# A change to a kernel

A Trainium2 kernel in raw Bass. Each change is traced through the code before it is run; then its result is given, and at the end why.

## The inputs

From the reference program:

~~~python
D_MODEL = 1024
BATCH = 1
SEQ = 256
DEPTH = 1
DEC_BATCH = 8
DEC_SEQ = 8
PAST_LEN = 2048
PAGE_SIZE = 128
D_CONV = D_MODEL // 2
CONV_WIDTH = 3
D_POOL = D_MODEL // 2
POOL_WINDOWS = (2, 4, 8, 16)
N_POOL_GROUPS = len(POOL_WINDOWS)
POOL_GROUP = D_POOL // N_POOL_GROUPS
POOL_HIST = max(POOL_WINDOWS) - 1
D_IN_PROJ = 3 * D_CONV + D_POOL + 2 * D_MODEL
SPLITS = [D_CONV, 2 * D_CONV, 3 * D_CONV, 3 * D_CONV + D_POOL, 3 * D_CONV + D_POOL + D_MODEL]
N_EXPERTS = 32
TOP_K = 4
D_EXPERT = D_MODEL
SWIGLU_LIMIT = 7.0
SWIGLU_ALPHA = 1.702
MOE_BLOCK = 128
LN_EPS = 1e-5
DEEPNORM_ALPHA = (2 * DEPTH) ** 0.25
DEEPNORM_BETA = (8 * DEPTH) ** -0.25
kernel_name = "hybrid_conv_pool_moe_decode_step"
_drawn_inputs = setup_inputs
def setup_inputs(seed: int = 0) -> dict:
    key = jax.random.key(seed)
    ks = jax.random.split(key, 26)
    def nrm(k, shape, scale):
        return jax.random.normal(k, shape, jnp.float32) * scale
    L, D, E, F = DEPTH, D_MODEL, N_EXPERTS, D_EXPERT
    return {
        "x_prompt": nrm(ks[0], (BATCH, SEQ, D), 1.0),
        "x_sample": nrm(ks[1], (DEC_BATCH, DEC_SEQ, D), 1.0),
        "c_prompt": nrm(ks[2], (BATCH, D), 1.0),
        "c_sample": nrm(ks[3], (DEC_BATCH, D), 1.0),
        "state_conv": nrm(ks[4], (L, DEC_BATCH, CONV_WIDTH - 1, D_CONV), 1.0),
        "state_pool": nrm(ks[5], (L, DEC_BATCH, POOL_HIST, D_POOL), 1.0),
        "w_ada": nrm(ks[6], (L, D, 6 * D), 0.5 * D ** -0.5),
        "b_ada": nrm(ks[7], (L, 6 * D), 0.02),
        "w_in": nrm(ks[8], (L, D, D_IN_PROJ), D ** -0.5),
        "conv_w": nrm(ks[9], (L, CONV_WIDTH, D_CONV), CONV_WIDTH ** -0.5),
        "w_out_a": nrm(ks[10], (L, D_CONV, D), D_CONV ** -0.5),
        "w_pool": nrm(ks[11], (L, N_POOL_GROUPS, POOL_GROUP, POOL_GROUP), POOL_GROUP ** -0.5),
        "ls_pool": 1.0 + nrm(ks[12], (L, D_POOL), 0.02),
        "w_out_b": nrm(ks[13], (L, D_POOL, D), D_POOL ** -0.5),
        "w_o": nrm(ks[14], (L, D, D), DEEPNORM_BETA * D ** -0.5),
        "ln1_g": 1.0 + nrm(ks[15], (L, D), 0.02),
        "ln1_b": nrm(ks[16], (L, D), 0.02),
        "w_router": nrm(ks[17], (L, D, E), D ** -0.5),
        "b_router": nrm(ks[18], (L, E), 0.01),
        "w_up": nrm(ks[19], (L, E, D, 2 * F), D ** -0.5),
        "b_up": nrm(ks[20], (L, E, 2 * F), 0.02),
        "w_down": nrm(ks[21], (L, E, F, D), DEEPNORM_BETA * F ** -0.5),
        "b_down": nrm(ks[22], (L, E, D), 0.02),
        "ln2_g": 1.0 + nrm(ks[23], (L, D), 0.02),
        "ln2_b": nrm(ks[24], (L, D), 0.02),
    }
def setup_inputs(seed=0):
    import zlib
    import numpy as np
    out = dict(_drawn_inputs(seed))
    spreads = {}
    factors = {'ls_pool': 33.834,
     'b_router': 26.016,
     'b_up': 26.596,
     'b_down': 42.538,
     'ln2_g': 24.454,
     'ln2_b': 23.958,
     'ln1_g': 2.679,
     'state_conv': 4.571,
     'ln1_b': 5.989}
    for name, (base, spread) in spreads.items():
        noise = np.random.default_rng([zlib.crc32(name.encode()), seed]).standard_normal(out[name].shape)
        drawn = base * np.exp(spread * noise) if base else spread * noise
        out[name] = __import__('jax').numpy.asarray(drawn.astype(out[name].dtype))
    for name, factor in factors.items():
        out[name] = (out[name] * factor).astype(out[name].dtype)
    return out
~~~

## The kernel

This version passes the check below. Parts that the changes do not touch are left out, as marked.

~~~python
from contextlib import ExitStack
import numpy as np
import concourse.bass as bass
from concourse import mybir
F32R = mybir.dt.float32r
F32 = mybir.dt.float32
BF16 = mybir.dt.bfloat16
I32 = mybir.dt.int32
U32 = mybir.dt.uint32
ALU = mybir.AluOpType
ACT = mybir.ActivationFunctionType
AX_X = mybir.AxisListType.X
P = 128
D = 1024
DC = 512
KC = D // P
NP_TOK = 256
NSEQ, TSEQ = 8, 8
NS_TOK = NSEQ * TSEQ
NT = NP_TOK + NS_TOK
ROWS = (P, P, NS_TOK)
NC_ROWS = 1 + NSEQ
HIST_C, HIST_P = 2, 15
# ... lines 24 to 26 left out
SLOTS = 64
MAXR = -(-NT // SLOTS)
NROUND = 64
# ... lines 30 to 40 stand in the diff
CH = 4096
UP_CHUNKS, DOWN_CHUNKS = 4, 4
EXPERT_CHUNKS = UP_CHUNKS + DOWN_CHUNKS
# ... lines 44 to 47 left out
O_N = (22, 23)
FRONT_SLOT = (0, 1, 2, 3, 4, 5, 0, 1, 4, 1, 5, 1, 0, 1, 4, 1, 5, 1, 0, 1, 4, 1, 2, 3)
HIGH_SLOT = (2, 3)
# ... lines 51 to 62 stand in the diff
FRONT = (
    [(name, n % 8) for n, name in enumerate(EARLY)]
    + [("ada1", 7), ("ada2", 7)]
    + [(name, (n + 6) % 7) for n, name in enumerate(PROJ)]
    + [(name, n % 8) for n, name in enumerate(LATE)]
# ... lines 68 to 82 left out
def program(nc, a, o):
    ctx = ExitStack()
    with ctx:
        def sb(name, shape, dt=F32):
            return ctx.enter_context(nc.sbuf_tensor(name, shape, dt))
        def sem(name):
            return ctx.enter_context(nc.semaphore(name))
        start = -(-nc.sbuf_base // 32) * 32
        ring = sb("ring", [P, RING, CH])
        front = sb("front", [P, 18720])
        hx = sb("hx", [P, 3, D])
        parts_home = sb("parts_home", [P, 4 * D])
        const = sb("const", [P, C_N])
# ... lines 96 to 100 left out
        def region(t, at, *shape):
            n = int(np.prod(shape))
            v = t[:, at:at + n]
            if len(shape) == 2:
                return v.rearrange("p (a b) -> p a b", a=shape[0])
            if len(shape) == 3:
                return v.rearrange("p (a b c) -> p a b c", a=shape[0], b=shape[1])
            return v
        ident = const[:, C_ID:C_ID + P]
        iota = const[:, C_IOTA:C_IOTA + NT]
        rank_of_slot = const[:, C_IOTA + 1:C_IOTA + 1 + NT]
        const16 = const[:, C_BF:C_N].bitcast(BF16)
        tri = const16[:, BF_TRI:BF_TRI + P]
        tri_twice = const16[:, BF_TRI2:BF_TRI2 + P]
        ones = const16[:, BF_ONE:BF_ONE + P]
        tri_incl = const16[:, BF_TRI1:BF_TRI1 + E]
# ... lines 117 to 123 stand in the diff
        u_high = nc.alloc_sbuf_tensor_at("u_high", [P, KC, NT], F32R, offset=start + 4 * (RING * CH + 18720))
        b_T = region(front, 2560, 4, NT)
        c_T = region(front, 3840, 4, NT)
        z_p = region(front, 5120, 4, HIST_C + NP_TOK)
        z_s = region(front, 6152, 4, NSEQ, HIST_C + TSEQ)
        pool_p = region(front, 6472, 4, HIST_P + NP_TOK)
        pool_s = region(front, 7556, 4, NSEQ, HIST_P + TSEQ)
        diff_T = region(front, 8292, 4, NT)
# ... lines 132 to 135 left out
        sum_p = region(front, 17252, 2, HIST_P + NP_TOK)
        sum_s = region(front, 17800, 2, NSEQ, HIST_P + TSEQ)
        keep_s = region(front, 18168, 4, NSEQ, HIST_C)
        keep_ps = region(front, 18232, 4, NSEQ, HIST_P)
        c_rows = region(front, 12132, D)
        chan_rows = region(front, 13156, P)
        conv_hist = region(front, 10852, DC)
        pool_hist = region(front, 11364, DC)
        mod = region(parts_home, 0, 3, 512)
        b_ada_rows = region(parts_home, 1536, 3, 512)
        v_parts = parts_home.bitcast(BF16).rearrange("p (i d) -> p i d", i=8)
        out_rows = region(parts_home, 0, 3, D)
        tail_rows = region(front, 0, 4 * D)
# ... lines 149 to 155 stand in the diff
        b_up_parts = region(front, 5120, D).bitcast(BF16)
        v_T = region(front, 8292, KC, NT)
        hot = region(front, 6144, NT)
        S_first = region(front, 7952, 3, SLOTS)
        S = region(front, 6472, 3 * SLOTS // 2).bitcast(BF16).rearrange("p (t s) -> p t s", t=3)
        x_rows = region(front, 7048, 512)
        up_sel = region(front, 7560, SLOTS).bitcast(BF16)
# ... lines 163 to 168 left out
        x_T = region(front, 10852, 4, P)
# ... lines 170 to 179 left out
        w_pool = region(small, 160, 4, P)
        w_router = region(small, 160, KC, E)
        b_router = region(small, 672 - 256, E)
        mod_T = region(front, 17252 - 0, 4, P)
# ... lines 184 to 205 left out
        chunk_landed = [sem(f"chunk_landed{s}") for s in range(RING)]
        chunk_used = [sem(f"chunk_used{s}") for s in range(RING)]
# ... lines 208 to 213 stand in the diff
        bada_landed = sem("bada_landed")
        pool_w_landed = sem("pool_w_landed")
        router_landed = sem("router_landed")
        norm1_landed = sem("norm1_landed")
        tail_landed = sem("tail_landed")
        bias_landed = sem("bias_landed")
        mod_stored = sem("mod_stored")
# ... lines 221 to 224 left out
        diff_ready = sem("diff_ready")
# ... lines 226 to 229 left out
        keep_ready = sem("keep_ready")
# ... lines 231 to 300 left out
        LAST_PROJ = f"proj{4 * IN_ORDER[7] + 3}"
        def wait_full(eng, name):
            b, n = front_place(name)
            eng.wait_ge(bank_full[b], n + 1)
            return bank[b]
        def wait_read(eng, name):
            b, n = front_place(name)
            eng.wait_ge(bank_free[b], n + 1)
        @block.sync
        def _(sp):
            w_ada = a["w_ada"][0].rearrange("(k p) n -> p k n", p=P)
            w_in = a["w_in"][0].rearrange("(k p) n -> p k n", p=P)
            def front_chunk(n, src, shape):
                s = front_slot(n)
                if n in O_N:
                    wait_chunk_read(sp, IN_N[6 + O_N.index(n)])
                if len(in_slot(n)) > 1:
                    wait_chunk_read(sp, in_slot(n)[-2])
                dst = ring[:, s, :].rearrange("p (a b) -> p a b", a=shape[0])
                sp.dma_start(dst, src).then_inc(chunk_landed[s], 16)
            def ada_chunk(third, i):
                front_chunk(ADA_N[third][i], w_ada[:, 2 * i:2 * i + 2, third * 2048:(third + 1) * 2048], (2, 2048))
# ... lines 323 to 325 left out
            def x_rows_in():
                sp.dma_start(hx[:, 0:2, :], a["x_prompt"][0].rearrange("(t p) d -> p t d", p=P)).then_inc(x_landed, 16)
                sp.dma_start(hx[0:NS_TOK, 2, :], a["x_sample"].rearrange("s t d -> (s t) d")).then_inc(x_landed, 16)
            def store_mod(n):
                wait_read(sp, f"ada{n}")
# ... lines 331 to 337 stand in the diff
            sp.dma_start(chan_rows[12:16, :], a["ls_pool"][0].rearrange("(b i) -> b i", i=P)).then_inc(rows_landed, 16)
            x_rows_in()
# ... lines 340 to 350 stand in the diff
            for i in (3, 4, 5):
                in_chunk(i)
                ada_chunk(1, i - 2)
            in_chunk(6)
            ada_chunk(2, 0)
            store_mod(1)
            in_chunk(7)
            ada_chunk(2, 1)
            front_chunk(OUTA_N, a["w_out_a"][0].rearrange("(k p) n -> p k n", p=P), (4, D))
            ada_chunk(2, 2)
            front_chunk(OUTB_N, a["w_out_b"][0].rearrange("(k p) n -> p k n", p=P), (4, D))
            ada_chunk(2, 3)
# ... lines 363 to 373 stand in the diff
                for s in range(NSEQ):
                    sp.dma_start(ring[TSEQ * s:TSEQ * (s + 1), ROW_SLOT[1], lo:hi],
                                 mod_rows[1 + s, at:to].partition_broadcast(TSEQ)).then_inc(sample_landed, 16)
# ... lines 377 to 386 stand in the diff
                else:
                    src = a["w_down"][0].rearrange("e (m p b) n -> p e m (b n)", m=DOWN_CHUNKS, p=P)[:, e, c - UP_CHUNKS]
                sp.dma_start(expert_chunk_at(c), src).then_inc(expert_landed[c], 16)
            for c in range(EXPERT_CHUNKS):
                s = EXPERT_SLOT[c if c < UP_CHUNKS else UP_CHUNKS + (c - UP_CHUNKS) // 2]
                if s in ROW_SLOT:
                    sp.wait_ge(v_ready, 3)
                else:
                    wait_chunk_read(sp, last_in_slot(s))
                expert_chunk(c, 0)
            sp.wait_ge(table_ready, 1)
            ends_with = {UP_CHUNKS - 1: B_UP[1], EXPERT_CHUNKS - 1: B_DOWN}
            with sp.Fori(1, E) as e:
                rounds_done = sp.value_load(table[0:1, bass.ds(e + 127, 1)], min_val=1, max_val=52)
                for c in range(EXPERT_CHUNKS):
                    if c in ends_with:
                        sp.wait_ge(bank_full[ends_with[c]], rounds_done + front_uses(ends_with[c]))
                    else:
                        sp.wait_ge(expert_used[c], rounds_done)
                    expert_chunk(c, e)
        @block.gpsimd
        def _(pool):
            pool.dma_start(w_pool, a["w_pool"][0].rearrange("g c d -> c g d")).then_inc(pool_w_landed, 16)
# ... lines 410 to 420 left out
            for dst, n, i in rows:
                pool.dma_start(dst, state_rows[0:n, i, :]).then_inc(out_stored, 16)
# ... lines 423 to 425 left out
            wait_full(pool, "state_ps")
# ... lines 427 to 429 left out
            done = [0]
            def part(ins):
                done[0] += 1
                ins.then_inc(parts_step, 1)
                pool.wait_ge(parts_step, done[0])
# ... lines 435 to 481 left out
            pool.wait_ge(tail_landed, 16 * (3 + NSEQ))
# ... lines 483 to 504 left out
        def _(pe):
            mm = nc.tensor.matmul
            def take(name):
                b, n = front_place(name)
                if n:
                    pe.wait_ge(bank_free[b], n)
                return bank[b]
            def done(name, ins):
                ins.then_inc(bank_full[front_place(name)[0]], 1)
# ... lines 514 to 517 left out
            pe.wait_ge(const_landed, 16)
            pe.wait_ge(rows_landed, 64)
            ps = take("c_T")
            for k in range(KC):
                last = nc.tensor.transpose(ps[:, k * NC_ROWS:(k + 1) * NC_ROWS], c_rows[0:NC_ROWS, k * P:(k + 1) * P],
                                           ident[0:NC_ROWS, 0:NC_ROWS])
            done("c_T", last)
            ps = take("chan_T")
            done("chan_T", nc.tensor.transpose(ps[:, 0:16], chan_rows[0:16, :], ident[0:16, 0:16]))
            def ada(third, i):
                ps = take(f"ada{third}") if i == 0 else bank[front_place(f"ada{third}")[0]]
                if i == 0:
                    n = 5 if third == 0 else 4
                    mm(ps[:, :], mod_sel[0:n, :], b_ada_rows[0:n, third, :], start=True, stop=False)
                w = chunk(ADA_N[third][i]).rearrange("p (a b) -> p a b", a=2)
                for kk in range(2):
                    k = 2 * i + kk
                    for q in range(4):
                        last = mm(ps[32 * q:32 * q + NC_ROWS, :], sc_T[:, k, :], w[:, kk, q * 512:(q + 1) * 512],
                                  start=False, stop=k == KC - 1)
                if i < 3:
                    last.then_inc(chunk_used[front_slot(ADA_N[third][i])], 1)
                else:
                    done(f"ada{third}", last)
            pe.wait_ge(x_landed, 32)
            for k in range(KC):
                ps = take(f"x_T{k}")
                for t in range(3):
# ... lines 546 to 566 stand in the diff
                for k in range(KC):
                    pe.wait_ge(u_prompt_ready, k + 1)
                    pe.wait_ge(u_sample_ready, k + 1)
                    for j in range(4):
                        last = mm(blocks[j][:, 0:NT], w[:, k, j * P:(j + 1) * P], u_T[:, k, :], start=k == 0, stop=k == KC - 1)
                        if k == KC - 1:
                            done(f"proj{4 * m4 + j}", last)
                    if k < KC - 1:
                        last.then_inc(u_read, 1)
            def proj(i, m4):
                low = ring_parts[:, front_slot(IN_N[i]), :].rearrange("p (k m) -> p k m", k=KC)
                high = ring_parts[:, HIGH_SLOT[i % 2], :].rearrange("p (k m) -> p k m", k=KC)
                blocks = [take(f"proj{4 * m4 + j}") for j in range(4)]
                def pass_over(j, w, u, k, start=False, stop=False):
                    return mm(blocks[j][:, 0:NT], w[:, k, j * P:(j + 1) * P], u[:, k, :], start=start, stop=stop)
# ... lines 582 to 593 left out
                for j in range(4):
                    for k in range(KC):
                        if j == 0 and k % 2 == 0:
# ... lines 597 to 622 stand in the diff
                    for k in range(4):
                        last = mm(ps[:, 0:NT], w[:, k, m * P:(m + 1) * P], y[:, k, :], start=k == 0, stop=k == 3)
                    done(f"{name}{m}", last)
            pe.wait_ge(conv_ready, 4)
            out("out_a", chunk(OUTA_N).rearrange("p (k m) -> p k m", k=4), y_in_T, range(8))
            for g in range(4):
                wait_read(pe, f"pool{g}")
            out("out_b", chunk(OUTB_N).rearrange("p (k m) -> p k m", k=4), yg_T, range(8))
            wo = [chunk(n).rearrange("p (k m) -> p k m", k=4) for n in O_N]
            def o_prompt(t):
                for h in range(2):
                    ps = take(f"o{t}{h}")
                    for k in range(KC):
                        if t == 0 and h == 0:
                            wait_read(pe, f"out_b{k}")
                        last = mm(ps[:, :], ga_T[:, k, t * P:(t + 1) * P], wo[k // 4][:, k % 4, h * 512:(h + 1) * 512],
# ... lines 639 to 641 left out
                    done(f"o{t}{h}", last)
            o_prompt(0)
            ps = take("o2")
# ... lines 645 to 659 left out
            def logits(t):
                ps = take(f"logits{t}")
                for k in range(KC):
                    if k % 4 == 0:
                        wait_read(pe, f"v_T{t}{k // 4}")
                    last = mm(ps[0:ROWS[t], 0:E], v_T[:, k, t * P:t * P + ROWS[t]], w_router[:, k, :],
                              start=k == 0, stop=k == KC - 1)
                done(f"logits{t}", last)
# ... lines 668 to 671 left out
            def gather(n, x_rows_read):
# ... lines 673 to 675 left out
                for i, (t, at, r) in enumerate(GATHER):
                    for h in range(2):
                        last = mm(bank[B_X][64 * h:64 * h + 64, :], S[0:r, t, :], v_parts[0:r, at, h * 512:(h + 1) * 512],
                                  start=i == 0, stop=i == len(GATHER) - 1)
                last.then_inc(bank_full[B_X], 1)
            def x_transposes(n, xT_read=None):
                pe.wait_ge(x_rows_ready, n + 1)
                if xT_read is not None:
                    pe.wait_ge(xT_ready, xT_read)
                for q in range(4):
# ... lines 686 to 691 stand in the diff
                for i in range(t + 1):
                    lhs = ones if i < t else tri if t < 2 else tri_twice
                    last = mm(ps[:, t * E:(t + 1) * E], lhs[0:ROWS[i], :], mask[0:ROWS[i], i, :], start=i == 0, stop=i == t)
            done("rank", last)
            ps = take("counts")
            for t in range(3):
                last = mm(ps[0:E, 0:1], mask[0:ROWS[t], t, :], ones[0:ROWS[t], 0:1], start=t == 0, stop=t == 2)
            done("counts", last)
            def route_transposes(name, i):
                ps = take(name)
                for t in range(3):
                    r = ROWS[t]
                    last = nc.tensor.transpose(ps[:, t * P:t * P + r], route_rows[0:r, i, t, :], ident[0:r, 0:r])
                done(name, last)
            pe.wait_ge(rounds_ready, 1)
            ps = take("bounds")
            done("bounds", mm(ps[0:E, 0:1], tri_incl[0:E, :], rounds[0:E, :], start=True, stop=True))
# ... lines 709 to 711 left out
            ps = take("table")
            mm(ps[0:1, 0:NROUND], ones[0:E, 0:1], passed[0:E, :], start=True, stop=True)
            mm(ps[0:1, NROUND:2 * NROUND], rounds[0:E, :], passed[0:E, :], start=True, stop=True)
            done("table", mm(ps[0:1, 2 * NROUND:2 * NROUND + E], rounds[0:E, :], tri_incl[0:E, :], start=True, stop=True))
# ... lines 716 to 807 left out
        def _(act):
            AF = nc.scalar.activation
            def free(name, ins):
                ins.then_inc(bank_free[front_place(name)[0]], 1)
            ps = wait_full(act, "c_T")
            AF(sg_c, ps[:, 0:KC * NC_ROWS].rearrange("p (k b) -> p k b", k=KC), ACT.Sigmoid).then_inc(c_sig_ready, 1)
            def high_of_u(k):
                act.wait_ge(u_prompt_ready, k + 1)
                act.wait_ge(u_sample_ready, k + 1)
                AF(u_high[:, k, :], u_T[:, k, :], ACT.Copy).then_inc(u_high_ready, 1)
            def split_high(i):
# ... lines 819 to 823 left out
                for q in range(4):
                    part = slice(q * 1024, (q + 1) * 1024)
                    AF(ring_parts[:, HIGH_SLOT[i % 2], part], ring[:, s, part], ACT.Copy).then_inc(w_high_ready, 1)
            for k in range(KC):
                ps = wait_full(act, f"x_T{k}")
                free(f"x_T{k}", AF(u_T[:, k, :], ps[:, 0:NT], ACT.Copy))
            wait_read(act, "mod_T")
            for k in range(KC):
                q, blk = divmod(k, 4)
                wait_read(act, f"x_T{k}")
                AF(u_T[:, k, 0:NP_TOK], u_T[:, k, 0:NP_TOK], ACT.Identity, bias=mod_T[:, blk, 32 * q:32 * q + 1],
                   scale=mod_T[:, blk, 32 * q + 64:32 * q + 65]).then_inc(u_prompt_ready, 1)
            for k in range(KC):
                high_of_u(k)
            def mod_copy(third):
                ps = wait_full(act, f"ada{third}")
                free(f"ada{third}", AF(mod[:, third, :], ps[:, :], ACT.Copy))
            split_high(1)
            for i, m4 in enumerate(IN_ORDER):
                for m in range(4 * m4, 4 * m4 + 4):
                    ps = wait_full(act, f"proj{m}")
                    if m4 == 0:
                        free(f"proj{m}", AF(b_T[:, m, :], ps[:, 0:NT], ACT.Copy))
                    elif m4 == 1:
                        free(f"proj{m}", AF(c_T[:, m - 4, :], ps[:, 0:NT], ACT.Copy))
                    elif m4 >= 4:
                        dst = ga_T if m < 24 else gb_T
                        free(f"proj{m}", AF(dst[:, (m - 16) % 8, :], ps[:, 0:NT], ACT.Sigmoid))
                if i + 2 < 8:
# ... lines 853 to 861 stand in the diff
                act.wait_ge(var_ready, n + 1)
                AF(rstd[0:r, :], aggr[0:r, 1:2], ACT.Sqrt).then_inc(sqrt_ready, 1)
# ... lines 864 to 867 left out
            def vT_copy(t):
                r = ROWS[t]
                for half in range(2):
                    ps = wait_full(act, f"v_T{t}{half}")[:, :].rearrange("p (k t) -> p k t", k=4)
                    free(f"v_T{t}{half}", AF(v_T[:, 4 * half:4 * half + 4, t * P:t * P + r], ps[:, :, 0:r], ACT.Copy))
            def part_of_v(t, q):
# ... lines 874 to 878 left out
                if (t, q) == (2, 1):
                    AF(v_parts[NS_TOK:P, PART_AT[t][0], :], V[0:r, t, :], ACT.Copy)
                AF(v_parts[0:r, PART_AT[t][q], :], V[0:r, t, :], ACT.Copy).then_inc(v_part_ready, 1)
# ... lines 882 to 885 left out
            AF(ln_rows[0:NS_TOK, 512:], ps[64:P, :], ACT.Copy).then_inc(o2_moved, 1)
# ... lines 887 to 895 left out
            act.wait_ge(mod_stored, 16 * 8)
            for t, q in PARTS[:3]:
                part_of_v(t, q)
            def x_copy(n):
                act.wait_ge(bank_full[B_X], front_uses(B_X) + n + 1)
                AF(x_rows[:, :], bank[B_X][:, :], ACT.Copy).then_inc(x_rows_ready, 1)
            def xT_copy(n):
                act.wait_ge(bank_full[B_XT], front_uses(B_XT) + 2 * n + 1)
                AF(x_T[:, :, :], bank[B_XT][:, :].rearrange("p (q s) -> p q s", q=4), ACT.Copy).then_inc(xT_ready, 1)
            def route_copy(name, i):
                ps = wait_full(act, name)
                free(name, AF(route_T[:, i, :], ps[:, 0:NT], ACT.Copy))
            act.wait_ge(b_down_landed, 64)
            AF(O_high[:, :], b_down_raw[:, :], ACT.Copy).then_inc(O_high_ready, 1)
            ps = wait_full(act, "gate_T")
            act.wait_ge(cleared, 1)
            AF(onehot_T[:, 0:NT], ps[:, 0:NT], ACT.Copy).then_inc(gate_high_ready, 1)
# ... lines 913 to 920 left out
            with act.Fori(0, G) as g:
# ... lines 922 to 925 left out
                act.wait_ge(bank_full[B_T], front_uses(B_T) + 2 * g + 2)
                AF(act_T[:, :, :], bank[B_T][:, :].rearrange("p (q s) -> p q s", q=4), ACT.Copy).then_inc(actT_ready, 1)
# ... lines 928 to 933 stand in the diff
            norm_row(3, out_rows[:, 0, :])
            root(4, P)
# ... lines 936 to 938 left out
        def _(dve):
# ... lines 940 to 950 left out
            def free(name, ins):
                b, n = front_place(name)
                signal(ins, bank_free[b], n + 1)
            TS, TT, STT = v.tensor_scalar, v.tensor_tensor, v.scalar_tensor_tensor
            signal(v.memset(b_ada_rows[0:32, 0, :], 1.0), ones_ready, 1)
            step(v.memset(z_p[:, :, 0:HIST_C], 0.0))
            step(v.memset(pool_p[:, :, 0:HIST_P], 0.0))
            dve.wait_ge(c_sig_ready, 1)
            ps = wait_full(dve, "c_T")
# ... lines 960 to 969 stand in the diff
            free("mod_T", v.tensor_copy(mod_T, ps[:, :].rearrange("p (b r) -> p b r", b=4)))
            by_seq = lambda t: t.rearrange("p (s t) -> p s t", s=NSEQ)
            wide = lambda t: t[:, 1:NC_ROWS].unsqueeze(2).to_broadcast([P, NSEQ, TSEQ])
            for k in range(KC):
                q, blk = divmod(k, 4)
                sh, sc = mod_T[:, blk, 32 * q:32 * q + NC_ROWS], mod_T[:, blk, 32 * q + 64:32 * q + 64 + NC_ROWS]
# ... lines 976 to 981 stand in the diff
                    dve.wait_ge(u_read, k + 1)
                else:
                    wait_full(dve, f"proj{4 * IN_ORDER[0] + 3}")
                signal(TT(u_low[:, k, :], u_T[:, k, :], u_high[:, k, :].bitcast(F32), ALU.subtract), u_low_ready, k + 1)
            for b in range(4):
                ps = wait_full(dve, f"proj{8 + b}")
                wait_read(dve, f"proj{4 + b}")
                step(TT(z_p[:, b, HIST_C:], ps[:, 0:NP_TOK], c_T[:, b, 0:NP_TOK], ALU.mult))
                free(f"proj{8 + b}", TT(z_s[:, b, :, HIST_C:], by_seq(ps[:, NP_TOK:NT]), by_seq(c_T[:, b, NP_TOK:]), ALU.mult))
            for b in range(4):
                ps = wait_full(dve, f"proj{12 + b}")
                step(v.tensor_copy(pool_p[:, b, HIST_P:], ps[:, 0:NP_TOK]))
# ... lines 994 to 999 stand in the diff
                while reach < w:
                    dp, ds_ = sum_p[:, n % 2, :], sum_s[:, n % 2, :, :]
                    lo = 2 * reach - 1
                    step(TT(dp[:, lo:], src_p[:, lo:], src_p[:, lo - reach:HIST_P + NP_TOK - reach], ALU.add))
                    step(TT(ds_[:, :, lo:], src_s[:, :, lo:], src_s[:, :, lo - reach:HIST_P + TSEQ - reach], ALU.add))
                    src_p, src_s = dp, ds_
                    reach, n = 2 * reach, n + 1
                step(STT(diff_T[:, g, 0:NP_TOK], src_p[:, HIST_P:], 1.0 / w, pool_p[:, g, HIST_P:], ALU.mult, ALU.subtract))
                step(TT(diff_T[:, g, 0:HIST_P], src_p[:, HIST_P:2 * HIST_P], inv_count[:, g, :], ALU.mult))
                step(TT(diff_T[:, g, 0:HIST_P], diff_T[:, g, 0:HIST_P], pool_p[:, g, HIST_P:2 * HIST_P], ALU.subtract))
                signal(STT(by_seq(diff_T[:, g, NP_TOK:]), src_s[:, :, HIST_P:], 1.0 / w, pool_s[:, g, :, HIST_P:],
                           ALU.mult, ALU.subtract), diff_ready, g + 1)
            for b in range(4):
                wait_read(dve, f"proj{b}")
                yp, ys = y_in_T[:, b, 0:NP_TOK], by_seq(y_in_T[:, b, NP_TOK:])
                tap = lambda j: chan[:, 4 * j + b:4 * j + b + 1]
                step(TS(yp, z_p[:, b, 0:NP_TOK], tap(0), None, ALU.mult))
                step(TS(ys, z_s[:, b, :, 0:TSEQ], tap(0), None, ALU.mult))
                for j in (1, 2):
                    step(STT(yp, z_p[:, b, j:j + NP_TOK], tap(j), yp, ALU.mult, ALU.add))
                    step(STT(ys, z_s[:, b, :, j:j + TSEQ], tap(j), ys, ALU.mult, ALU.add))
                signal(TT(y_in_T[:, b, :], y_in_T[:, b, :], b_T[:, b, :], ALU.mult), conv_ready, b + 1)
            for g in range(4):
                ps = wait_full(dve, f"pool{g}")
                free(f"pool{g}", TS(yg_T[:, g, :], ps[:, 0:NT], chan[:, 12 + g:13 + g], None, ALU.mult))
            rows_of = lambda t: ring[0:ROWS[t], ROW_SLOT[t // 2], 0:3 * D].rearrange("p (i d) -> p i d", i=3)
            def gain_and_offset(i):
                dve.wait_ge(scale2_landed[i], (16, 16 * NSEQ)[i])
                vec, r = rows_of(2 * i), (P, NS_TOK)[i]
                tmp = ab_rows[0:r, :]
# ... lines 1030 to 1043 stand in the diff
                free(f"out_b{m}", TT(ga_T[:, m, :], ga_T[:, m, :], gb_T[:, m, :], ALU.add))
            normed = [0]
            def normalise(r, meanwhile=lambda: None):
# ... lines 1047 to 1056 left out
            def residual(t, h):
                r, half = ROWS[t], slice(h * 512, (h + 1) * 512)
                gate1, gated_o = rows_of(t)[:, 0, half], ln_rows[0:r, half]
                if t < 2:
                    ps = wait_full(dve, f"o{t}{h}")
                    free(f"o{t}{h}", TT(gated_o, ps[0:r, :], gate1, ALU.mult))
                elif h == 0:
                    ps = wait_full(dve, "o2")
                    free("o2", TT(gated_o, ps[0:r, :], gate1, ALU.mult))
# ... lines 1066 to 1070 left out
            def v_rows(t):
                i, r, vec = TILE_ORDER.index(t), ROWS[t], rows_of(t)
                row = V[0:r, t, :]
                normalise(r, meanwhile=lambda: step(STT(row, hx[0:r, t, :], aggr[0:r, 0:1], vec[:, 2, :], ALU.subtract, ALU.mult)))
# ... lines 1075 to 1081 stand in the diff
            residual(2, 1)
            v_rows(2)
# ... lines 1084 to 1087 left out
            for t in TILE_ORDER:
                r = ROWS[t]
                ps = wait_full(dve, f"logits{t}")
                free(f"logits{t}", TT(L[0:r, t, :], ps[0:r, 0:E], b_router[0:r, :], ALU.add))
# ... lines 1092 to 1203 left out
            dve.wait_ge(tail_landed, 16 * (3 + NSEQ))
# ... lines 1205 to 1228 left out
INPUTS = ["x_prompt", "x_sample", "c_prompt", "c_sample", "state_conv", "state_pool", "w_ada", "b_ada", "w_in",
          "conv_w", "w_out_a", "w_pool", "ls_pool", "w_out_b", "w_o", "ln1_g", "ln1_b", "w_router", "b_router",
          "w_up", "b_up", "w_down", "b_down", "ln2_g", "ln2_b"]
OUTPUTS = {"y_p": (1, NP_TOK, D), "y_s": (NSEQ, TSEQ, D), "conv_p": (1, 1, HIST_C, DC), "pool_p": (1, 1, HIST_P, DC),
           "conv_s": (1, NSEQ, HIST_C, DC), "pool_s": (1, NSEQ, HIST_P, DC)}
def constants():
    c = np.zeros((P, C_N), np.float32)
    c[:, C_ID:C_ID + P] = np.eye(P)
    c[:, C_ONE] = 1.0
    c[:, C_IOTA:C_IOTA + NT + 1] = np.arange(NT + 1)
    for g, w in enumerate(WINDOWS):
# ... lines 1240 to 1246 stand in the diff
        c[4, C_MOD + 32 * q:C_MOD + 32 * q + NC_ROWS] = 1.0
    h = np.zeros((P, BF_N), np.uint16)
    bf16_one = 0x3F80
    h[:, BF_TRI:BF_TRI + P] = np.triu(np.ones((P, P)), 1) * bf16_one
    h[:, BF_TRI2:BF_TRI2 + P] = np.tile(h[:, BF_TRI:BF_TRI + NS_TOK], 2)
    h[:, BF_ONE:BF_ONE + P] = bf16_one
    h[:, BF_TRI1:BF_TRI1 + E] = np.triu(np.ones((P, E))) * bf16_one
    c[:, C_BF:] = h.view(np.float32)
    return c
def kernel(**inputs):
# ... lines 1257 to 1259 left out
    arrays = {f"in_{n}": np.ascontiguousarray(inputs[n]) for n in INPUTS}
    arrays["in_const"] = constants()
    a = {n: nc.dram_tensor(f"in_{n}", arrays[f"in_{n}"].shape, F32, kind="ExternalInput").ap() for n in INPUTS + ["const"]}
# ... lines 1263 to 1266 left out
~~~

## The check

Each version is built for the chip and then run in the instruction-level simulator with its race detector on. The run must end, and the outputs must be finite and agree with the reference within bounds. A version can fail by a data race, a semaphore race, a deadlock, NaN or inf, wrong values, a read of memory that it has not written, or a refusal by the build. The simulator fills memory that was never written with NaN and refuses most reads of bytes that still belong to an earlier tile. The race detector takes semaphore waits and drains, with what follows from them, as order. Queue order serves between TensorE's matmuls and transposes, except in the row-tile case below; on another engine it does not order a compute instruction's write after an earlier compute instruction's read, whatever the distance. It also counts as data races, when nothing orders them, two engines on one PSUM bank and 32-partition quadrant, reads included; two matmuls from different row tiles of one tiling mode into one bank and quadrant; and two Pool instructions in which different Q7 cores both read or both write the same 16 partitions, the cores being counted from each operand's start partition. A wait on an engine's compute instruction covers its earlier compute instructions. Most reads of SBUF or PSUM bytes last written under another tensor's name are refused, padding included.

## Change 1, to the kernel above

~~~diff
--- before.py
+++ after.py
@@ -30,11 +30,10 @@
 LIMIT, SWISH = 7.0, 1.702
 EPS = 1e-5
 ALPHA = 2.0 ** 0.25
-C_ID, C_ONE, C_IOTA, C_INV = 0, 128, 129, 450
+C_ID, C_MOD, C_ONE, C_IOTA, C_INV = 0, 128, 256, 257, 578
 C_SEL = C_INV + 4 * HIST_P
 C_SLOT = C_SEL + E
-C_MOD = C_SLOT + 4 * SLOTS + 1
-C_BF = C_MOD + P
+C_BF = C_SLOT + 4 * SLOTS + 1
 BF_TRI, BF_TRI2, BF_ONE, BF_TRI1, BF_N = 0, 128, 256, 384, 416
 C_N = C_BF + BF_N // 2
 RING = 6
@@ -51,12 +50,12 @@
 ROW_SLOT = (5, 1)
 EXPERT_SLOT = (0, 4, 2, 3, 5, 1)
 IN_ORDER = (1, 2, 0, 3, 4, 5, 6, 7)
-EARLY = ["c_T", "chan_T"] + [f"x_T{k}" for k in range(KC)] + ["conv_hist_T", "pool_hist_T", "ada0", "mod_T"]
+EARLY = ["c_T", "chan_T"] + [f"x_T{k}" for k in range(KC)] + ["ada0", "conv_hist_T", "mod_T", "pool_hist_T"]
+STATES = ("state_cp", "state_cs", "state_pp", "state_ps")
 PROJ = [f"proj{4 * m4 + j}" for m4 in IN_ORDER for j in range(4)]
+PROJ[28:28] = [f"pool{g}" for g in range(4)] + list(STATES)
 LATE = (
-    [f"pool{g}" for g in range(4)]
-    + ["state_cp", "state_cs", "state_pp", "state_ps"]
-    + [f"out_a{m}" for m in range(8)] + [f"out_b{m}" for m in range(8)]
+    [f"out_a{m}" for m in range(8)] + [f"out_b{m}" for m in range(8)]
     + ["o00", "o01", "o2", "o10", "o11", "v_T00", "v_T01", "logits0", "v_T20", "v_T21", "logits2", "v_T10", "v_T11",
        "logits1", "rank", "counts", "bounds", "table", "rank_T", "gate_T"]
 )
@@ -117,7 +116,7 @@
         sel3 = const[:, C_SEL:C_SEL + E]
         mod_sel = const[:, C_MOD:C_MOD + P]
         inv_count = region(const, C_INV, 4, HIST_P)
-        slot_of_row = const[:, C_SLOT:C_MOD]
+        slot_of_row = const[:, C_SLOT:C_BF]
         u_T = region(front, 0, KC, NT)
         ring_parts = nc.alloc_sbuf_tensor_at("ring_parts", [P, RING, CH], F32R, offset=start)
         u_low = nc.alloc_sbuf_tensor_at("u_low", [P, KC, NT], F32R, offset=start + 4 * RING * CH)
@@ -149,7 +148,7 @@
         sg_c = region(small, 0, KC, NC_ROWS)
         sc_T = region(small, 72, KC, NC_ROWS)
         chan = region(small, 144, 16)
-        state_rows = region(front, 0, 4, DC)
+        state_rows = region(parts_home, 2048, 4, DC)
         V = region(front, 0, 3, D)
         b_up_rows = region(front, 3072, 2 * D)
         norm1_rows = region(front, 3072, 2, D)
@@ -208,6 +207,7 @@
         expert_landed = [sem(f"expert_landed{c}") for c in range(EXPERT_CHUNKS)]
         expert_used = [sem(f"expert_used{c}") for c in range(EXPERT_CHUNKS)]
         const_landed = sem("const_landed")
+        tables_landed = sem("tables_landed")
         rows_landed = sem("rows_landed")
         x_landed = sem("x_landed")
         hist_landed = sem("hist_landed")
@@ -331,7 +331,7 @@
                 for q in range(4):
                     sp.dma_start(mod_rows[:, n * 2048 + q * 512:n * 2048 + (q + 1) * 512],
                                  mod[32 * q:32 * q + NC_ROWS, n, :]).then_inc(mod_stored, 16)
-            sp.dma_start(const[:, :], a["const"]).then_inc(const_landed, 16)
+            sp.dma_start(const[:, 0:C_ONE], a["const"][:, 0:C_ONE]).then_inc(const_landed, 16)
             sp.dma_start(c_rows[0:1, :], a["c_prompt"]).then_inc(rows_landed, 16)
             sp.dma_start(c_rows[1:NC_ROWS, :], a["c_sample"]).then_inc(rows_landed, 16)
             sp.dma_start(chan_rows[0:12, :], a["conv_w"][0].rearrange("j (b i) -> (j b) i", i=P)).then_inc(rows_landed, 16)
@@ -340,11 +340,12 @@
             ada_chunk(0, 0)
             sp.wait_ge(ones_ready, 1)
             sp.dma_start(b_ada_rows[0:4, :, :], a["b_ada"][0].rearrange("(n q m) -> q n m", n=3, q=4)).then_inc(bada_landed, 16)
+            for i in (1, 2, 3):
+                ada_chunk(0, i)
             sp.dma_start(conv_hist[0:NSEQ * HIST_C, :], a["state_conv"][0].rearrange("s t d -> (s t) d")).then_inc(hist_landed, 16)
             sp.dma_start(pool_hist[0:NSEQ * HIST_P, :], a["state_pool"][0].rearrange("s t d -> (s t) d")).then_inc(hist_landed, 16)
-            for i in (1, 2, 3):
-                ada_chunk(0, i)
             in_chunk(0)
+            sp.dma_start(const[:, C_ONE:], a["const"][:, C_ONE:]).then_inc(tables_landed, 16)
             in_chunk(1)
             in_chunk(2)
             ada_chunk(1, 0)
@@ -363,11 +364,9 @@
             def o_chunk(i):
                 front_chunk(O_N[i], a["w_o"][0, i * 512:(i + 1) * 512, :].rearrange("(k p) n -> p k n", p=P), (4, D))
             o_chunk(0)
-            wait_full(sp, LAST_PROJ)
-            x_rows_in()
             for r in ROW_SLOT:
                 wait_chunk_read(sp, last_in_slot(r))
-            sp.wait_ge(mod_stored, 16 * 4)
+            store_mod(2)
             def mod_for_tokens(at, to, prompt_landed, sample_landed):
                 lo, hi = at - 2 * D, to - 2 * D
                 sp.dma_start(ring[:, ROW_SLOT[0], lo:hi], mod_rows[0, at:to].partition_broadcast(P)).then_inc(prompt_landed, 16)
@@ -377,10 +376,11 @@
             sp.dma_start(ring[:, ROW_SLOT[0], 3 * D:], a["ln1_g"][0].partition_broadcast(P)).then_inc(norm1_landed, 16)
             sp.dma_start(ring[:, ROW_SLOT[1], 3 * D:], a["ln1_b"][0].partition_broadcast(P)).then_inc(norm1_landed, 16)
             mod_for_tokens(2 * D, 4 * D, norm1_landed, norm1_landed)
-            o_chunk(1)
-            store_mod(2)
             sp.wait_ge(mod_stored, 16 * 8)
             mod_for_tokens(4 * D, 5 * D, scale2_landed[0], scale2_landed[1])
+            wait_full(sp, LAST_PROJ)
+            x_rows_in()
+            o_chunk(1)
             def expert_chunk(c, e):
                 if c < UP_CHUNKS:
                     src = a["w_up"][0].rearrange("e (k p b) m -> p e k (b m)", k=UP_CHUNKS, p=P)[:, e, c]
@@ -546,21 +546,23 @@
                     r = ROWS[t]
                     last = nc.tensor.transpose(ps[:, t * P:t * P + r], hx[0:r, t, k * P:(k + 1) * P], ident[0:r, 0:r])
                 done(f"x_T{k}", last)
+            wait_read(pe, "c_T")
+            pe.wait_ge(bada_landed, 16)
+            for i in range(4):
+                ada(0, i)
             pe.wait_ge(hist_landed, 32)
-            for name, src, r in (("conv_hist_T", conv_hist, 16), ("pool_hist_T", pool_hist, 120)):
+            def hist(name, src, r):
                 ps = take(name)
                 for blk in range(4):
                     last = nc.tensor.transpose(ps[:, blk * r:(blk + 1) * r], src[0:r, blk * P:(blk + 1) * P], ident[0:r, 0:r])
                 done(name, last)
-            wait_read(pe, "c_T")
-            pe.wait_ge(bada_landed, 16)
-            for i in range(4):
-                ada(0, i)
+            hist("conv_hist_T", conv_hist, 16)
             wait_read(pe, "ada0")
             ps = take("mod_T")
             for blk in range(4):
                 last = nc.tensor.transpose(ps[:, blk * P:(blk + 1) * P], mod[:, 0, blk * P:(blk + 1) * P], ident)
             done("mod_T", last)
+            hist("pool_hist_T", pool_hist, 120)
             def proj_plain(m4):
                 w = chunk(IN_N[0]).rearrange("p (k m) -> p k m", k=KC)
                 blocks = [take(f"proj{4 * m4 + j}") for j in range(4)]
@@ -597,26 +599,29 @@
                             pe.wait_ge(w_low_ready, 4 * (i - 1) + k // 2 + 1)
                         last = pass_over(j, low, u_high, k, stop=k == KC - 1)
                     done(f"proj{4 * m4 + j}", last)
+            def pool_and_states():
+                pe.wait_ge(pool_w_landed, 16)
+                for g in range(4):
+                    pe.wait_ge(diff_ready, g + 1)
+                    ps = take(f"pool{g}")
+                    done(f"pool{g}", mm(ps[:, 0:NT], w_pool[:, g, :], diff_T[:, g, :], start=True, stop=True))
+                pe.wait_ge(keep_ready, 2)
+                pieces = (("state_cp", 2, lambda b: z_p[:, b, NP_TOK:]),
+                          ("state_cs", 16, lambda b: keep_s[:, b, :, :].rearrange("p s t -> p (s t)")),
+                          ("state_pp", 15, lambda b: pool_p[:, b, NP_TOK:]),
+                          ("state_ps", 120, lambda b: keep_ps[:, b, :, :].rearrange("p s t -> p (s t)")))
+                for name, r, piece in pieces:
+                    ps = take(name)
+                    for b in range(4):
+                        last = nc.tensor.transpose(ps[0:r, b * P:(b + 1) * P], piece(b), ident)
+                    done(name, last)
             proj_plain(IN_ORDER[0])
             ada(1, 0)
             for i in range(1, 8):
                 proj(i, IN_ORDER[i])
                 ada(*divmod(i + 4, 4))
-            pe.wait_ge(pool_w_landed, 16)
-            for g in range(4):
-                pe.wait_ge(diff_ready, g + 1)
-                ps = take(f"pool{g}")
-                done(f"pool{g}", mm(ps[:, 0:NT], w_pool[:, g, :], diff_T[:, g, :], start=True, stop=True))
-            pe.wait_ge(keep_ready, 2)
-            pieces = (("state_cp", 2, lambda b: z_p[:, b, NP_TOK:]),
-                      ("state_cs", 16, lambda b: keep_s[:, b, :, :].rearrange("p s t -> p (s t)")),
-                      ("state_pp", 15, lambda b: pool_p[:, b, NP_TOK:]),
-                      ("state_ps", 120, lambda b: keep_ps[:, b, :, :].rearrange("p s t -> p (s t)")))
-            for name, r, piece in pieces:
-                ps = take(name)
-                for b in range(4):
-                    last = nc.tensor.transpose(ps[0:r, b * P:(b + 1) * P], piece(b), ident)
-                done(name, last)
+                if i == 6:
+                    pool_and_states()
             def out(name, w, y, ms):
                 for m in ms:
                     ps = take(f"{name}{m}")
@@ -686,6 +691,7 @@
                     last = nc.tensor.transpose(bank[B_XT][:, q * P:(q + 1) * P],
                                                x_rows.rearrange("r (k p b) -> r k b p", k=2, b=2)[:, q // 2, q % 2, :], ident)
                 last.then_inc(bank_full[B_XT], 1)
+            pe.wait_ge(tables_landed, 16)
             pe.wait_ge(mask_ready, 1)
             ps = take("rank")
             for t in range(3):
@@ -853,9 +859,10 @@
                     split_high(i + 2)
                 if i in (3, 7):
                     mod_copy(i // 4 + 1)
-            for i, (name, r) in enumerate((("state_cp", 2), ("state_cs", 16), ("state_pp", 15), ("state_ps", 120))):
-                ps = wait_full(act, name)
-                free(name, AF(state_rows[0:r, i, :], ps[0:r, :], ACT.Copy))
+                if i == 6:
+                    for n, (name, r) in enumerate(zip(STATES, (2, 16, 15, 120))):
+                        ps = wait_full(act, name)
+                        free(name, AF(state_rows[0:r, n, :], ps[0:r, :], ACT.Copy))
             def root(n, r):
                 if n:
                     act.wait_ge(row_normed, n)
@@ -928,6 +935,7 @@
                 xT_copy(g + 1)
                 act.wait_ge(bank_full[B_DOWN], g + front_uses(B_DOWN) + 1)
                 AF(O_high[:, :], bank[B_DOWN][:, :], ACT.Copy).then_inc(O_high_ready, 1)
+            act.wait_ge(tables_landed, 16)
             AF(rstd, const[:, C_ONE:C_ONE + 1], ACT.Sqrt).then_inc(sqrt_table, 1)
             act.wait_ge(sqrt_table, 1)
             root(3, P)
@@ -960,10 +968,6 @@
             free("c_T", TT(sc_T, ps[:, 0:KC * NC_ROWS].rearrange("p (k b) -> p k b", k=KC), sg_c, ALU.mult))
             ps = wait_full(dve, "chan_T")
             free("chan_T", v.tensor_copy(chan, ps[:, 0:16]))
-            ps = wait_full(dve, "conv_hist_T")
-            free("conv_hist_T", v.tensor_copy(z_s[:, :, :, 0:HIST_C], ps[:, 0:64].rearrange("p (b s t) -> p b s t", b=4, s=NSEQ)))
-            ps = wait_full(dve, "pool_hist_T")
-            free("pool_hist_T", v.tensor_copy(pool_s[:, :, :, 0:HIST_P], ps[:, 0:480].rearrange("p (b s t) -> p b s t", b=4, s=NSEQ)))
             ps = wait_full(dve, "ada0")
             free("ada0", v.tensor_copy(mod[:, 0, :], ps[:, :]))
             ps = wait_full(dve, "mod_T")
@@ -976,6 +980,10 @@
                 wait_read(dve, f"x_T{k}")
                 step(TT(by_seq(u_T[:, k, NP_TOK:]), by_seq(u_T[:, k, NP_TOK:]), wide(sc), ALU.mult))
                 signal(TT(by_seq(u_T[:, k, NP_TOK:]), by_seq(u_T[:, k, NP_TOK:]), wide(sh), ALU.add), u_sample_ready, k + 1)
+            ps = wait_full(dve, "conv_hist_T")
+            free("conv_hist_T", v.tensor_copy(z_s[:, :, :, 0:HIST_C], ps[:, 0:64].rearrange("p (b s t) -> p b s t", b=4, s=NSEQ)))
+            ps = wait_full(dve, "pool_hist_T")
+            free("pool_hist_T", v.tensor_copy(pool_s[:, :, :, 0:HIST_P], ps[:, 0:480].rearrange("p (b s t) -> p b s t", b=4, s=NSEQ)))
             for k in range(KC):
                 dve.wait_ge(u_high_ready, k + 1)
                 if k < KC - 1:
@@ -994,6 +1002,7 @@
                 free(f"proj{12 + b}", v.tensor_copy(pool_s[:, b, :, HIST_P:], by_seq(ps[:, NP_TOK:NT])))
             signal(v.tensor_copy(keep_s, z_s[:, :, :, TSEQ:]), keep_ready, 1)
             signal(v.tensor_copy(keep_ps, pool_s[:, :, :, TSEQ:]), keep_ready, 2)
+            dve.wait_ge(tables_landed, 16)
             for g, w in enumerate(WINDOWS):
                 src_p, src_s = pool_p[:, g, :], pool_s[:, g, :, :]
                 reach, n = 1, 0
@@ -1030,14 +1039,11 @@
                 step(STT(tmp, vec[:, 2, :], 1.0, ring[0:r, ROW_SLOT[1], 3 * D:], ALU.add, ALU.mult))
                 step(TT(vec[:, 1, :], vec[:, 1, :], tmp, ALU.add))
                 step(STT(vec[:, 2, :], vec[:, 2, :], 1.0, ring[0:r, ROW_SLOT[0], 3 * D:], ALU.add, ALU.mult))
-            dve.wait_ge(norm1_landed, 16 * (3 + NSEQ))
             for m in range(KC):
                 ps = wait_full(dve, f"out_a{m}")
                 wait_read(dve, f"proj{16 + m}")
                 free(f"out_a{m}", TT(ga_T[:, m, :], ga_T[:, m, :], ps[:, 0:NT], ALU.mult))
             for m in range(KC):
-                if m in (2, 5):
-                    gain_and_offset(m // 4)
                 ps = wait_full(dve, f"out_b{m}")
                 wait_read(dve, f"proj{24 + m}")
                 step(TT(gb_T[:, m, :], gb_T[:, m, :], ps[:, 0:NT], ALU.mult))
@@ -1075,7 +1081,10 @@
                 signal(STT(row, row, rstd[0:r, :], vec[:, 1, :], ALU.mult, ALU.add), v_ready, i + 1)
             dve.wait_ge(x_landed, 64)
             dve.wait_ge(out_stored, 64)
+            dve.wait_ge(norm1_landed, 16 * (3 + NSEQ))
+            gain_and_offset(0)
             residual(0, 0)
+            gain_and_offset(1)
             residual(0, 1)
             v_rows(0)
             residual(2, 0)
@@ -1240,7 +1249,7 @@
         c[:, C_INV + g * HIST_P:C_INV + (g + 1) * HIST_P] = 1.0 / np.minimum(w, np.arange(HIST_P) + 1)
     for q in range(3):
         c[32 * q:32 * q + E, C_SEL:C_SEL + E] = np.eye(E)
-    c[:, C_SLOT:C_MOD] = np.arange(P)[:, None] % SLOTS + 1 + np.arange(4 * SLOTS + 1)[None, :]
+    c[:, C_SLOT:C_BF] = np.arange(P)[:, None] % SLOTS + 1 + np.arange(4 * SLOTS + 1)[None, :]
     for q in range(4):
         c[q, C_MOD + 32 * q:C_MOD + 32 * q + NC_ROWS] = 1.0
     for q in (2, 3):
~~~

### Trace

1. Hunks in diff order.
- Constants: `C_MOD` moves to column 128, and `C_ONE`, `C_IOTA`, `C_INV` shift up; `slot_of_row` ends at `C_BF`.
- `EARLY` is reordered; `PROJ` gains pool and state names at index 28; `LATE` loses them. PSUM banks move.
- `state_rows` moves from `front` 0 to `parts_home` 2048.
- New semaphore `tables_landed`; the const load is split in two.
- SP: history loads go after the ada chunks. `sp.wait_ge(mod_stored, 16 * 4)` becomes `store_mod(2)`; `x_rows_in()` and `o_chunk(1)` go later.
- PE: `ada(0, i)` precedes the history transposes; `pool_and_states()` runs after i == 6; a wait on `tables_landed` before rank.
- ACT: state copies run at i == 6; a wait on `tables_landed` near the tail.
- DVE: history copies come after the u_sample loop; a wait on `tables_landed` before the windows; `gain_and_offset` moves next to `residual(0, …)`.
- `constants()`: the slot table ends at `C_BF`.

2. Constant columns. Ident is 0..127, mod_sel 128..255, one 256, iota 257..577 (321 values). `C_INV` = 578, `C_SEL` = 578 + 60 = 638, `C_SLOT` = 638 + 32 = 670, `C_BF` = 670 + 257 = 927. The old sum was 799 + 128 = 927 too. `rank_of_slot` ends at 258 + 320 = 578. No overlap, and `C_N` is unchanged.

3. Does anything read the late half of const too early? Early PE work reads `ident` and `mod_sel`, both below 256 and covered by `const_landed`. DVE reads `inv_count` after its `tables_landed` wait. PE waits before `tri`, ACT before `C_ONE` at the tail. Pool's uses are largely left out. DVE passes `tables_landed` before `diff_ready`, PE needs that before `pool{g}` and then state_ps, so whatever follows Pool's `wait_full(pool, "state_ps")` inherits the order.

4. Early banks. c_T 0, chan_T 1, x_T0..5 in 2..7, x_T6 0, x_T7 1, ada0 2, conv_hist_T 3, mod_T 4, pool_hist_T 5. PE takes them in that order: ada(0), `hist("conv_hist_T"…)`, mod_T, `hist("pool_hist_T"…)`. The first projections take 6, 0, 1, 2, whose last readers were x_T4, x_T6, x_T7, ada0, none needing later PE work. proj(1) takes 3, 4, 5, 6: bank 3 needs the DVE copy of conv_hist_T, which follows the u_sample loop. That loop needs only x_T and mod_T. No cycle.

5. Middle banks. Index 28 gives (28 + 6) % 7 = 6: pool0 6, pool1 0, pool2 1, pool3 2, state_cp 3, state_cs 4, state_pp 5, state_ps 6. The last four projections are at 36..39, banks 0..3. IN_ORDER entries 0..6 fill 28 names, so insertion after i == 6 matches PE's order. state_ps needs pool0 freed. DVE frees it after the conv loop, which needs proj0..3 (i = 2) and c_T products (i = 1). Banks 0, 1, 2 for proj(7) need pool1..3 freed by DVE, and bank 3 needs state_cp freed by ACT at i == 6. ACT reaches that after proj24..27, already done. No deadlock. Bank 7 holds x_T5, ada1, ada2, then out_a7 in order.

6. Does `state_rows` at 2048 trample bias rows? `b_ada_rows` is 1536..3071; third 1 is 2048..2559 and third 2 is 2560..3071. `state_rows` i = 0 covers 2048..2559, i = 1 covers 2560..3071. The bias of third 1 is read by `ada(1, 0)`, that of third 2 by `ada(2, 0)`, from divmod(8, 4) at i = 4. ACT writes state_rows only after `wait_full(act, name)` on transposes issued after i = 6, and that wait covers PE's earlier matmuls. `mod` ends at 1535, so `mod_copy(2)` is clear of it.

7. Can `v_parts` overwrite state_rows while the output DMAs read it? DVE has `dve.wait_ge(out_stored, 64)` before the first V row, for four DMAs. The copies into v_parts read V. Their waits are partly left out (874 to 878), but they must follow `v_ready`, which follows that wait. Nothing visible contradicts it.

8. `x_rows_in()` overwrites hx, which aliases `u_high`. `wait_full(sp, LAST_PROJ)` still stands directly before it, and proj31 is still the last projection. `o_chunk(1)` merely issues later; PE needs it only from the `wo` line on. The ring slots of `gain_and_offset` are guarded by `dve.wait_ge(norm1_landed, 16 * (3 + NSEQ))`: 2 norm vectors + 1 prompt + 8 samples = 11. That count agrees, and `scale2_landed` is still waited inside the function.

9. Does `store_mod(2)` in its new place hang? It waits on `wait_read(sp, "ada2")`, i.e. ACT's `mod_copy(2)` at i == 7. The preceding waits on slots 5 and 1 end with chunk 21, the ada(2, 3) weights, loaded before. PE reaches ada(2, 3) without o_chunk(1) or x rows. No cycle.

10. What orders the reads of `mod_rows`? `store_mod(1)` is issued between `ada_chunk(2, 0)` and `in_chunk(7)`. Its four DMAs write `mod_rows[:, n * 2048 + q * 512:…]` with n = 1, DRAM columns 2048..4095, each `.then_inc(mod_stored, 16)`, reaching 64. Next, `mod_for_tokens(2 * D, 4 * D, norm1_landed, norm1_landed)` reads `mod_rows[0, at:to]` and `mod_rows[1 + s, at:to]` with at = 2048, to = 4096: exactly those bytes.

11. Which wait stands between them now? The old line was `sp.wait_ge(mod_stored, 16 * 4)`; the diff removes it. `store_mod(2)` contains only `wait_read(sp, f"ada{n}")` and four more DMAs into columns 4096..6143. The following `ln1_g` and `ln1_b` loads carry no wait. `sp.wait_ge(mod_stored, 16 * 8)` comes after the first `mod_for_tokens` and before the 4 * D..5 * D one, so it protects only the second call.

12. Could another path give the order? The slot waits are on PE reads of chunks, and bank_free[7] is raised by ACT's PSUM copy. No printed line before that point makes PE or ACT depend on `mod_stored`; ACT's `act.wait_ge(mod_stored, 16 * 8)` comes after o2 work. That both DMAs leave from SP is no help: the Trainium skill's DMA page, under "Two DMAs through the same engine are not ordered", says a DMA reading what an earlier one wrote can see stale data, and only the completion semaphore gives order. The long interval between them is likely to let the data land, so values may be right, but the detector takes only waits as order.

13. A remaining place: Pool's lines 427 to 429 after `wait_full(pool, "state_ps")` now may run before proj(7). What they write is left out, so no finding rests on them.

14. Weighing: banks, constants, aliases and progress close. The DRAM write by `store_mod(1)` and the broadcast read by the first `mod_for_tokens` have no printed order, independent of schedule. The forecast is a reported data race on `mod_rows`; stale or NaN data is only a less likely consequence.

Verdict before the run: it fails with a data race (chance of passing: 5 in 100).

### Result

The version passed the check.

## Why change 1 passed

A near version failed with a semaphore race:

~~~text
SemaphoreRace: SP (I-74) increments semaphore 144:const_landed from 16 to 32 and is not ordered after PE (I-433)'s wait for it >= 16, which can be met by SP (I-58) (incremented it to 16) and also by this update: on hardware the wait may pass after either.
~~~

From that version to this one:

~~~diff
--- before.py
+++ after.py
@@ -149,5 +149,5 @@
         sc_T = region(small, 72, KC, NC_ROWS)
         chan = region(small, 144, 16)
-        state_rows = region(front, 0, 4, DC)
+        state_rows = region(parts_home, 2048, 4, DC)
         V = region(front, 0, 3, D)
         b_up_rows = region(front, 3072, 2 * D)
@@ -208,4 +208,5 @@
         expert_used = [sem(f"expert_used{c}") for c in range(EXPERT_CHUNKS)]
         const_landed = sem("const_landed")
+        tables_landed = sem("tables_landed")
         rows_landed = sem("rows_landed")
         x_landed = sem("x_landed")
@@ -345,5 +346,5 @@
             sp.dma_start(pool_hist[0:NSEQ * HIST_P, :], a["state_pool"][0].rearrange("s t d -> (s t) d")).then_inc(hist_landed, 16)
             in_chunk(0)
-            sp.dma_start(const[:, C_ONE:], a["const"][:, C_ONE:]).then_inc(const_landed, 16)
+            sp.dma_start(const[:, C_ONE:], a["const"][:, C_ONE:]).then_inc(tables_landed, 16)
             in_chunk(1)
             in_chunk(2)
@@ -691,5 +692,5 @@
                                                x_rows.rearrange("r (k p b) -> r k b p", k=2, b=2)[:, q // 2, q % 2, :], ident)
                 last.then_inc(bank_full[B_XT], 1)
-            pe.wait_ge(const_landed, 32)
+            pe.wait_ge(tables_landed, 16)
             pe.wait_ge(mask_ready, 1)
             ps = take("rank")
@@ -935,5 +936,5 @@
                 act.wait_ge(bank_full[B_DOWN], g + front_uses(B_DOWN) + 1)
                 AF(O_high[:, :], bank[B_DOWN][:, :], ACT.Copy).then_inc(O_high_ready, 1)
-            act.wait_ge(const_landed, 32)
+            act.wait_ge(tables_landed, 16)
             AF(rstd, const[:, C_ONE:C_ONE + 1], ACT.Sqrt).then_inc(sqrt_table, 1)
             act.wait_ge(sqrt_table, 1)
@@ -1002,5 +1003,5 @@
             signal(v.tensor_copy(keep_s, z_s[:, :, :, TSEQ:]), keep_ready, 1)
             signal(v.tensor_copy(keep_ps, pool_s[:, :, :, TSEQ:]), keep_ready, 2)
-            dve.wait_ge(const_landed, 32)
+            dve.wait_ge(tables_landed, 16)
             for g, w in enumerate(WINDOWS):
                 src_p, src_s = pool_p[:, g, :], pool_s[:, g, :, :]
~~~

The likeliest break is the semaphore of the split constant load. The first half raises `const_landed` and PE starts on `pe.wait_ge(const_landed, 16)`. The second half raises its own semaphore through `.then_inc(tables_landed, 16)`, and PE, ACT and DVE wait for that at 16. In the near version the second half also raised `const_landed`. The message names that update, SP (I-74), from 16 to 32, unordered after PE (I-433)'s wait for 16. The rule comes from the message: a wait must not be open to a further increment that is ordered neither after it nor after the increments that it counted.

The near version also kept `state_rows` at `front` 0, in the bytes of `u_T` that `u_low` has taken over by then. The projections from i = 1 on work from `u_low` and `u_high`, so proj(7), issued after the state transposes, most likely still reads those bytes (the lines that name `u_low` there are left out). Moving it to `parts_home` 2048 removes that fault (not run).

The `mod_rows` read passes although `sp.wait_ge(mod_stored, 16 * 4)` is gone. Counting loads from 0, the last in slots 5 and 1 are 16 (`in_chunk(7)`) and 21 (`ada_chunk(2, 3)`), both issued after `store_mod(1)`. SP waits for PE's reads of them, and PE waited for their landing, for load 21 itself and for load 16 through ACT's split. This likely extends to the earlier stores, which SP issued too. The Trainium skill's DMA page says that completion is not FIFO per issuing engine, and the order it offers an author is the DMA's own completion semaphore. It also says that a semaphore increment lands only after every earlier write of the same SDMA engine, so a later load over all 16 engines may cover the stores. Whether it does so here on a chip was not run.

The trace in hindsight. Step 12 went wrong: "No printed line before that point makes PE or ACT depend on `mod_stored`". It looked only for that semaphore and said "the detector takes only waits as order". It never asked whether the waits on SP's later loads cover the earlier stores. Step 14 repeats the error in "have no printed order". `wait_chunk_read(sp, last_in_slot(r))` waits, through PE, on loads issued after `store_mod(1)`, which the load order and `FRONT_SLOT` show. Its DMA-page argument follows that page's rule for the chip, but the verdict concerned the simulator.

Step 9 was loose: slot 5 ends with chunk 16, and only slot 1 ends with chunk 21. Step 3 checked who reads the late constants but never asked why the second half needs a separate semaphore. Step 6 checked the new home of `state_rows` without naming `u_low`, in the bytes of `u_T`, as the reason to leave the old one.

To carry over. When one load is split in two, check that no wait for the first half can also be met by the second half's increment. When a direct DMA wait is removed, check the waits on later loads from the same engine, and keep the simulator's order apart from the chip's, where the rule is to wait on the DMA's own completion semaphore.
